# A change to a kernel

A Trainium2 kernel in raw Bass. Each change is traced through the code before it is run; then its result is given, and at the end why.

## The inputs

From the reference program:

~~~python
D_MODEL = 1024
BATCH = 1
SEQ = 1024
DEPTH = 1
HEAD_DIM = 64
N_HEADS_DIL = 8
N_HEADS_SB = 8
DIL_WIDTH = N_HEADS_DIL * HEAD_DIM
SB_WIDTH = N_HEADS_SB * HEAD_DIM
DIL_PATTERNS = ((128, 1), (512, 4), (2048, 16))
BLOCK = 128
ROPE_THETA = 500000.0
ROPE_DIM = HEAD_DIM // 4
N_MEM = 256
N_HEADS_MEM = 4
MEM_HEAD_DIM = 128
MEM_WIDTH = N_HEADS_MEM * MEM_HEAD_DIM
D_FF = -(-(8 * D_MODEL) // (3 * 256)) * 256
IN_COLS = 3 * DIL_WIDTH + 3 * SB_WIDTH + 2 * D_MODEL
RMS_EPS = 1e-6
MAX_POS_OFFSET = 1024
kernel_name = "hybrid_dilated_stickbreak_gated_block"
_drawn_inputs = setup_inputs
def setup_inputs(seed: int = 0) -> dict:
    key = jax.random.key(seed)
    ks = jax.random.split(key, 20)
    def w(k, shape):
        return jax.random.normal(k, shape, jnp.float32) * (shape[-2] ** -0.5)
    def gain(k, shape):
        return 1.0 + 0.01 * jax.random.normal(k, shape, jnp.float32)
    x = jax.random.normal(ks[0], (BATCH, SEQ, D_MODEL), jnp.float32)
    mem = jax.random.normal(ks[1], (BATCH, N_MEM, D_MODEL), jnp.float32)
    offs = jax.random.randint(ks[2], (BATCH, 1), 0, MAX_POS_OFFSET, dtype=jnp.int32)
    positions = offs + jnp.arange(SEQ, dtype=jnp.int32)[None, :]
    return {
        "x": x,
        "mem": mem,
        "positions": positions,
        "g_mix": gain(ks[3], (DEPTH, D_MODEL)),
        "w_in": w(ks[4], (DEPTH, D_MODEL, IN_COLS)),
        "w_up_a": w(ks[5], (DEPTH, DIL_WIDTH, D_MODEL)),
        "w_up_b": w(ks[6], (DEPTH, SB_WIDTH, D_MODEL)),
        "w_out": w(ks[7], (DEPTH, D_MODEL, D_MODEL)),
        "g_mem_q": gain(ks[8], (DEPTH, D_MODEL)),
        "g_mem_kv": gain(ks[9], (DEPTH, D_MODEL)),
        "w_q_mem": w(ks[10], (DEPTH, D_MODEL, MEM_WIDTH)),
        "w_kv_mem": w(ks[11], (DEPTH, D_MODEL, 2 * MEM_WIDTH)),
        "w_o_mem": w(ks[12], (DEPTH, MEM_WIDTH, D_MODEL)),
        "g_ffn": gain(ks[13], (DEPTH, D_MODEL)),
        "w_ffn_gate": w(ks[14], (DEPTH, D_MODEL, D_FF)),
        "w_ffn_up": w(ks[15], (DEPTH, D_MODEL, D_FF)),
        "w_ffn_down": w(ks[16], (DEPTH, D_FF, D_MODEL)),
        "g_final": gain(ks[17], (D_MODEL,)),
    }
def setup_inputs(seed=0):
    import zlib
    import numpy as np
    out = dict(_drawn_inputs(seed))
    spreads = {}
    factors = {'g_mix': 8.0, 'g_mem_q': 8.0, 'g_mem_kv': 8.0, 'g_ffn': 7.79, 'g_final': 5.751}
    for name, (base, spread) in spreads.items():
        noise = np.random.default_rng([zlib.crc32(name.encode()), seed]).standard_normal(out[name].shape)
        drawn = base * np.exp(spread * noise) if base else spread * noise
        out[name] = __import__('jax').numpy.asarray(drawn.astype(out[name].dtype))
    for name, factor in factors.items():
        out[name] = (out[name] * factor).astype(out[name].dtype)
    return out
~~~

## The kernel

This version passes the check below. Parts that the changes do not touch are left out, as marked.

~~~python
from contextlib import ExitStack
import concourse.bass as bass
from concourse import mybir
ALU = mybir.AluOpType
ACT = mybir.ActivationFunctionType
F32 = mybir.dt.float32
F32R = mybir.dt.float32r
I32 = mybir.dt.int32
AX_X = mybir.AxisListType.X
P = 128
T = 1024
D = 1024
KT = D // P
HALF = 512
NB = T // P
HD = 64
PAIRS = 4
NM = 256
MH = 4
FF = 2816
FPAIRS = FF // P // 2
EPS = 1e-6
EARLY_H = 5
TINY = -1.0e30
NEG_MAX = -3.0e38
TILES_IN = 10
# ... lines 27 to 33 stand in the diff
GROUPS = 2 * FPAIRS
def chunks_of(mixer, blocks):
    return [(mixer, b, c, min(4, b + 1 - c)) for b in blocks for c in reversed(range(0, b + 1, 4))]
CHUNKS = chunks_of("A", range(NB)) + chunks_of("B", reversed(range(NB)))
N_CHUNKS = len(CHUNKS)
# ... lines 39 to 44 left out
def opens(s):
    _, b, c, n = CHUNKS[s]
# ... lines 47 to 73 left out
        self.after = {"dve": [[] for _ in range(SLOTS + 2)], "act": [[] for _ in range(SLOTS + 2)]}
# ... lines 75 to 89 left out
        for (n, half), s in self.end.items():
# ... lines 91 to 94 left out
ROUND = Plan(("KB", "QB", "QA", "KA", "VB", "VA", "G0", "G1", "G2", "G3"),
# ... lines 96 to 107 left out
def blk(n, size=P):
    return slice(n * size, (n + 1) * size)
def build(nc, xT, memT, positions, gains, weights, ident_d, rope_d, bias_d, mask_d, outT):
    with ExitStack() as ctx:
# ... lines 112 to 119 left out
        stage = keep("w_stage", [P, 2, KT * P], F32)
        w_hi = keep("w_hi", [P, 2, KT * P], F32R)
        w_lo = keep("w_lo", [P, 2, KT * P], F32R)
# ... lines 123 to 126 left out
        rms = keep("rms", [P, T], F32)
# ... lines 128 to 133 left out
        def phase(*tensors):
            with ExitStack() as p:
                return [p.enter_context(nc.sbuf_tensor(n, s, d)) for n, s, d in tensors]
# ... lines 137 to 141 left out
        (_, vm_out, _, km_out) = phase(
            ("pad_x", [P, KT // 2, T], F32), ("vm_out", [P, 2, 2, MH * P], F32R),
            ("pad_k", [P, KT, T], F32), ("km_out", [P, 2, MH, NM], F32R))
# ... lines 145 to 159 left out
        o_a = [(oa_first[:, 0, :], oa_first[:, 1, :]), (qkA_q_hi[:], qkA_q_lo[:]), (qkA_k_hi[:], qkA_k_lo[:]),
               (vA_flat[:, blk(0, T)], vA_flat[:, blk(1, T)])]
        def ua(j):
            return (ua_hi if j < LIFT else ua_lo)[:, j % LIFT, :]
        (m_hi, m_lo, _, g_a, g_b, y_a, y_b) = phase(
            ("m_hi", [P, KT, T], F32R), ("m_lo", [P, KT, T], F32R), ("pad_g", [P, EARLY_H * T + HALF], F32),
            ("g_a", [P, 2, T], F32), ("g_b", [P, 2, T], F32),
            ("y_a", [P, 4, HALF], F32), ("y_b", [P, 2, HALF], F32))
        (_, h, sq, q_t) = phase(
            ("pad_m", [P, 2 * KT * T + HALF], F32), ("h", [P, KT, T], F32), ("sq", [P, T], F32), ("q_t", [P, T], F32))
        (qm_hi, qm_lo, km, vm, p_m, pm_hi, pm_lo) = phase(
            ("qm_hi", [P, MH, T], F32R), ("qm_lo", [P, MH, T], F32R),
            ("km", [P, 2, MH, NM], F32R), ("vm", [P, 2, 2, MH * P], F32R),
            ("p_m", [P, 3, 2, NM], F32), ("pm_hi", [P, 2, 2, 2 * P], F32R), ("pm_lo", [P, 2, 2, 2 * P], F32R))
        (left_b, g_f, u_f, snap, left_2, t_raw) = phase(
# ... lines 175 to 182 stand in the diff
                return n_hi[:, r, blk(k, HALF)], n_lo[:, r, blk(k, HALF)]
            if k == 2:
                return left_2[:, r, 0, :], left_2[:, r, 1, :]
            if name in ("A11", "A22"):
                at = blk(name == "A22", HALF)
                return n_hi[:, KT - 1, at], n_lo[:, KT - 1, at]
# ... lines 189 to 197 stand in the diff
            return {"B11": stage[:, 0, 0:HALF], "B21": stage[:, 0, HALF:], "T1": stage[:, 1, 0:HALF],
                    "B12": stage[:, 1, 0:HALF], "B22": stage[:, 1, HALF:]}[name]
        def ring(pos):
            return SLOT[pos] // 2, SLOT[pos] % 2 * HALF
        ps = ctx.enter_context(nc.psum_tensor("ps", [P, 8, HALF], F32))
# ... lines 203 to 206 left out
        w_in_s = [sem("w_stage0_in"), sem("w_stage1_in")]
        w_rounded, w_split, w_begun = sem("w_rounded"), sem("w_split"), sem("w_begun")
        bank_full, bank_free = sem("bank_full"), sem("bank_free")
        act_step, dve_step = sem("act_step"), sem("dve_step")
        squared, summed, mean_full, rms_raw, rms_ready = (
            sem("squared"), sem("summed"), sem("mean_full"), sem("rms_raw"), sem("rms_ready"))
        nhi_ready, nlo_ready = sem("nhi_ready"), sem("nlo_ready")
# ... lines 214 to 235 left out
        ms_full, mx_ready, mp_exp, mr_ready, mp_ready = (
            sem("ms_full"), sem("mx_ready"), sem("mp_exp"), sem("mr_ready"), sem("mp_ready"))
        mt_full, mt_hi, mt_lo, mav_full, om_hi, om_lo = (
            sem("mt_full"), sem("mt_hi"), sem("mt_lo"), sem("mav_full"), sem("om_hi"), sem("om_lo"))
        n21_s, sum_s = sem("n21_s"), sem("sum_s")
# ... lines 241 to 251 left out
        B_GATED = B_ROUND + (PAIRS - 1) * BANKS_ROUND + 2 * len(LAST.names)
# ... lines 253 to 255 left out
        B_QM = B_OUT + 2 * KT
        B_OM = B_QM + 2 * MH
        B_FF = B_OM + 2 * KT
        B_END = B_FF + 2 * KT * (FPAIRS - 1)
        W_MIX = 2 * MH
        W_GATED = W_MIX + PAIRS * TILES_IN
        W_OUT = W_GATED + KT
        W_QM = W_OUT + KT
        W_OM = W_QM + MH
        W_FF = W_OM + KT // 2
        W_DOWN = W_FF + 7 * GROUPS
        W_END = W_DOWN + 2 * (FPAIRS - 1)
        T_DOWN = W_FF + 2 * GROUPS
        assert W_FF % 2 == 0 and T_DOWN + 2 * FPAIRS == N_TILES
        NORM_AT = KT + 3
        POOL_NORMS = ((0, range(4, KT)), (1, range(6, KT)))
        DVE_NORMS = (range(4), range(6))
        def apart(eng):
# ... lines 274 to 283 stand in the diff
        def _(sp):
            sp.dma_start(gain[:], gains).then_inc(const_in, 16)
            sp.dma_start(rope_c[:], rope_d).then_inc(const_in, 16)
            sp.dma_start(pos_i[:], positions.partition_broadcast(P)).then_inc(pos_in, 16)
            sp.dma_start(stage[:, 0, :], weights[0]).then_inc(w_in_s[0], 16)
            for k in range(0, KT, 2):
                sp.dma_start(x_f[:, k, :], xT[k]).then_inc(tile_in[k], 16)
                if k == 0:
                    sp.dma_start(stage[:, 1, :], weights[1]).then_inc(w_in_s[1], 16)
# ... lines 293 to 295 left out
            with sp.Fori(1, W_FF // 2) as i:
                for b in range(2):
                    sp.wait_ge(w_split, i * 2 + (b - 1))
                    src = weights[bass.ds(i * 2 + b, 1), :, :].rearrange("o p n -> p (o n)")
                    sp.dma_start(stage[:, b, :], src).then_inc(w_in_s[b], 16)
# ... lines 301 to 309 left out
            def load_down(t):
                sp.wait_ge(w_split, W_DOWN + t - 1)
                sp.dma_start(stage[:, t % 2, :], weights[T_DOWN + t]).then_inc(w_in_s[t % 2], 16)
            for g in range(GROUPS):
                tile = W_FF + 2 * g
                split_before = W_FF + 7 * (g - 1)
                sp.wait_ge(w_split, split_before + 4 if g else W_FF - 1)
                sp.dma_start(stage[:, 0, 0:HALF], weights[tile][:, 0:HALF]).then_inc(b11_in, 16)
                if g == 0:
                    sp.dma_start(stage[:, 0, HALF:], weights[tile][:, HALF:]).then_inc(b21_in, 16)
                    sp.wait_ge(w_split, W_FF)
                sp.dma_start(stage[:, 1, :], weights[tile + 1]).then_inc(f2_in, 16)
                if g % 2 and g > 1:
                    store_hidden(g // 2 - 1)
                if g:
                    sp.wait_ge(w_split, split_before + 6)
                    sp.wait_ge(t_made, 4 * g)
                    sp.dma_start(stage[:, 0, HALF:], weights[tile][:, HALF:]).then_inc(b21_in, 16)
            sp.wait_ge(w_begun, W_DOWN - 7 + 3)
# ... lines 329 to 332 left out
            sp.wait_ge(w_begun, W_DOWN - 7 + 5)
            load_hidden(1)
            store_hidden(FPAIRS - 1)
            for p in range(1, FPAIRS):
                load_down(2 * p)
                load_down(2 * p + 1)
                if p + 1 < FPAIRS:
                    sp.wait_ge(w_begun, W_DOWN + 2 * p + 1)
# ... lines 341 to 351 left out
        def _(pool):
            def split(b, loaded, tile_free, number):
                pool.wait_ge(w_in_s[b], loaded)
                if tile_free is not None:
                    pool.wait_ge(w_begun, tile_free)
                apart(pool)
                for part in range(2):
                    at = blk(part, HALF)
                    ins = pool.tensor_scalar(w_hi[:, b, at], stage[:, b, at], 1.0, 1.0, ALU.mult, ALU.mult)
                ins.then_inc(w_rounded, 1)
                pool.wait_ge(w_rounded, number)
                for part in range(4):
                    at = blk(part, 2 * P)
                    ins = pool.tensor_tensor(w_lo[:, b, at], stage[:, b, at], w_hi[:, b, at].bitcast(F32), ALU.subtract)
                ins.then_inc(w_split, 1)
            for b in range(2):
                split(b, 16, None, b + 1)
# ... lines 369 to 385 stand in the diff
                    pool.wait_ge(w_rounded, g * 7 + (W_FF + pos + 1))
                    for part in range(2):
                        at = slice(c + part * 2 * P, c + (part + 1) * 2 * P)
                        ins = pool.tensor_tensor(w_lo[:, b, at], right(name)[:, blk(part, 2 * P)],
                                                 w_hi[:, b, at].bitcast(F32), ALU.subtract)
                    ins.then_inc(w_split, 1)
            for part in range(4):
                if part == 0:
                    pool.wait_ge(d_rounded, 1)
                if part == 2:
                    pool.wait_ge(w_rounded, W_DOWN + 1)
                at = blk(part, 2 * P)
                ins = pool.tensor_tensor(w_lo[:, 0, at], stage[:, 0, at], w_hi[:, 0, at].bitcast(F32), ALU.subtract)
            ins.then_inc(w_split, 1)
            split(1, W_FF // 2 * 16 + 16, W_DOWN + 1, W_DOWN + 2)
# ... lines 401 to 403 left out
            for c in range(0, 2 * KT, 2):
                part = rms[:, blk(c // KT, HALF)]
# ... lines 406 to 408 left out
                pool.tensor_tensor(part, part, sq[:, 0:HALF], ALU.add).then_inc(tail_even, 1)
            gained_so_far = 0
            for half, ks in POOL_NORMS:
                pool.wait_ge(rms_ready, 4 + half)
                for k in ks:
# ... lines 414 to 416 left out
                    pool.tensor_tensor(hk, hk, rms[:, blk(half, HALF)], ALU.mult).then_inc(out_ready_p, 1)
        @block.tensor
        def _(pe):
            def passes(bank, units, mv_hi, mv_lo, which, ks, first, last, wait=None):
                n = 0
                total = len(which) * len(ks)
                for p in which:
                    w = w_lo if p == 2 else w_hi
                    mv = mv_lo if p == 1 else mv_hi
                    for k in ks:
                        if wait and p != 2 and k in (ks[0], ks[-1]):
                            made, count = wait[p]
                            pe.wait_ge(made, count + (k == ks[-1]))
                        b, c = units(k)
                        ins = pe.matmul(bank, w[:, b, c:c + P], mv(k), start=(first and n == 0),
                                        stop=(last and n == total - 1))
                        if n == 0:
                            lead = ins
                        n += 1
                return lead, ins
            def begin_tile(number):
                pe.wait_ge(w_split, number)
# ... lines 439 to 449 left out
            for t in range(2 * MH):
# ... lines 451 to 470 left out
                if t < MH:
                    lead, last = passes(ps[:, 2 + t, 0:NM], lambda k: (t % 2, k * P), lambda k: mg_hi[:, k, :],
                                        lambda k: mg_lo[:, k, :], (0, 1, 2), range(KT), True, True)
                    last.then_inc(kv_full, 1)
                else:
                    first = t % 2 == 0
                    for mt in range(2):
                        item = MH + (t - MH) // 2 * 2 + mt
                        n = 0
                        for a, w in ((mg_hi, w_hi), (mg_lo, w_hi), (mg_hi, w_lo)):
                            for k in range(KT // 2):
                                last = pe.matmul(ps[:, 2 + item % 6, 0:NM], a[:, k + (0 if first else KT // 2), blk(mt)],
                                                 w[:, t % 2, blk(k, NM)], start=(first and n == 0),
                                                 stop=(not first and n == 3 * KT // 2 - 1))
                                if mt == 0 and n == 0:
                                    lead = last
# ... lines 487 to 491 left out
            def unit_pass(tile_number, buffer, half, p, banks_read):
# ... lines 493 to 496 left out
                lead, last = product(ps[:, half, :], buffer, half, (p,))
# ... lines 498 to 501 left out
            def up_a(n, half, which, banks_read):
# ... lines 503 to 510 left out
                lead, last = passes(
# ... lines 512 to 520 left out
            def round_(i, plan):
                base = i * N_CHUNKS
                bank = i * BANKS_ROUND + B_ROUND
                def logits(s):
                    m, qb, c, _ = CHUNKS[s]
                    at = slice(c * P, c * P + width(s))
# ... lines 527 to 553 left out
                def attend(s):
                    m, _, c, n = CHUNKS[s]
# ... lines 556 to 580 left out
                for s in range(SLOTS):
# ... lines 582 to 587 left out
                    for name, half, p in plan.fill[s]:
# ... lines 589 to 593 left out
                        elif name[0] == "U":
                            unit = plan.units[name] + half
                            lead, last = up_a(int(name[1]), half, (p,), bank + (unit - 1) if p == 0 else None)
# ... lines 597 to 606 left out
            pe.wait_ge(kv_lo_s, 2 * MH)
            for half in range(2):
                if half:
                    pe.wait_ge(vt_lo_s, half)
                pe.wait_ge(bank_free, B_MIX + 6)
# ... lines 612 to 615 left out
            for n in range(LIFT, KT):
                for half in range(2):
                    c = 2 * (n - LIFT) + half
                    _, last = up_a(n, half, (0, 1, 2), {0: B_GATED - 1, 1: B_GATED}.get(c, B_GATED + c - 3 if c > 3 else None))
                    last.then_inc(bank_full, 1)
            pe.wait_ge(ob_lo_s, KT - LIFT)
            for j in range(KT):
                if j % 2 == 0:
                    begin_tile(W_GATED + KT // 2 + j // 2 + 1)
                for half in range(2):
                    c = 2 * j + half
                    pe.wait_ge(bank_free, B_UP_B + c - 3)
                    lead, last = passes(
# ... lines 629 to 631 left out
                    if j % 2 == 0 and half == 0:
                        lead.then_inc(w_begun, 1)
                    last.then_inc(bank_full, 1)
            with pe.Fori(0, KT // 2) as i:
                for b in range(2):
                    begin_tile(i * 2 + (W_OUT + b + 1))
                    for half in range(2):
                        n = 2 * b + half
                        pe.wait_ge(bank_free, i * 4 + (B_OUT + n - 3))
                        if n == 0:
                            lead, last = product(ps[:, n, :], b, half, (0, 2, 1), m_hi, m_lo,
                                                 ((m_hi_s, 2 * KT - 2), (m_lo_s, 2 * KT - 2)))
                        else:
                            pe.wait_ge(m_lo_s, 2 * KT)
                            lead, last = product(ps[:, n, :], b, half, hi=m_hi, lo=m_lo)
                        if half == 0:
                            lead.then_inc(w_begun, 1)
                        last.then_inc(bank_full, 1)
            def q_pass(t, half, which, wait=None):
                p = which[0]
                if p == 0:
                    if half == 0:
                        begin_tile(W_QM + t + 1)
                    pe.wait_ge(bank_free, B_QM + 2 * t + half - (1 if t else 3))
                lead, last = product(ps[:, half, :], t % 2, half, which, wait=wait)
                if p == 0 and half == 0:
# ... lines 658 to 663 stand in the diff
            q_pass(1, 0, (0, 1, 2))
            pe.wait_ge(bank_free, B_QM)
            pe.wait_ge(kv_in, 64)
            for s in range(MU + 3):
                if s < MU:
                    hd, qp = divmod(s, HU)
                    if qp == 0:
                        pe.wait_ge(qm_lo_s, hd + 1)
                    if s >= 2:
                        pe.wait_ge(mp_exp, s - 1)
                    for j in range(2):
                        for n, (a, b) in enumerate(((qm_hi, 0), (qm_hi, 1), (qm_lo, 0))):
# ... lines 676 to 688 left out
                if 0 <= u < MU:
                    hd = u // HU
# ... lines 691 to 693 left out
                    if u >= 2:
                        pe.wait_ge(om_lo, u - 1)
                    n = 0
                    for a, b in ((0, pm_hi), (0, pm_lo), (1, pm_hi)):
                        for mt in range(2):
                            ins = pe.matmul(ps[:, 6 + u % 2, 0:2 * P], vm[:, a, mt, blk(hd)], b[:, u % 2, mt, :],
                                            start=(n == 0), stop=(n == 5))
                            n += 1
# ... lines 702 to 723 stand in the diff
                        (y, True, False), (z, True, False), (y, False, False), (z, False, True),
                        (y, False, False), (x, True, True), (y, False, True))):
                    name = ("A11", "S1", "S2", "S4", "S3", "A12", "A22")[pos]
                    b, c = ring(pos)
                    pe.wait_ge(w_split, g * 7 + (W_FF + pos + 1))
                    if pos == 0 and not first:
                        pe.wait_ge(c_read, g * 3 - 3)
                    if pos in (2, 3, 4, 6):
                        pe.wait_ge(snapped, g * 4 + {2: 1, 3: 2, 4: 3, 6: 4}[pos])
                    for p, w in enumerate((w_hi, w_hi, w_lo)):
                        for k in range(4):
                            if first and not up and k in (0, 3) and p < 2:
                                made = 7 * k + SPLIT_AS.index(name) + 1 if k else 21
                                pe.wait_ge((nhi_ready, nlo_ready)[p], 2 * KT + made)
                            ins = pe.matmul(ps[:, bank, :], w[:, b, c + k * P:c + (k + 1) * P], left(name, k)[p == 1],
                                            start=(opening and p == 0 and k == 0), stop=(closing and p == 2 and k == 3), skip_group_check=True)
# ... lines 740 to 746 stand in the diff
            with pe.Fori(1, FPAIRS) as i:
                seven(i * 2, False)
                seven(i * 2 + 1, True)
            def down(tile, buffer, start, seam=False):
                for n in range(KT):
                    b = n // 4
                    if n % 4 == 0:
                        begin_tile(tile + (b + 1))
                    for half in range(2):
# ... lines 756 to 758 left out
                        pe.wait_ge(bank_free, start + (c - 3))
                        lead, last = passes(
# ... lines 761 to 763 left out
                        if n % 4 == 0 and half == 0:
                            lead.then_inc(w_begun, 1)
                        last.then_inc(bank_full, 1)
# ... lines 767 to 785 left out
            for c in range(4):
                pe.wait_ge(bank_free, B_END + c - 3)
                lead, _ = last_down(c, (0,), False)
                if c == 0:
                    lead.then_inc(w_begun, 1)
            pe.wait_ge(a_lo_s, 2 * FPAIRS)
            for c in range(2 * KT):
                if c < 4:
                    _, last = last_down(c, (1,), True)
                else:
                    if c == 4:
                        begin_tile(W_END + 2)
                    pe.wait_ge(bank_free, B_END + c - 3)
                    lead, last = last_down(c, range(2), True)
                    if c == 4:
                        lead.then_inc(w_begun, 1)
                last.then_inc(bank_full, 1)
# ... lines 803 to 806 left out
        def _(act):
# ... lines 808 to 816 left out
            def factors(number):
                if number == 1:
                    act.wait_ge(bank_free, B_MIX)
                else:
                    act.wait_ge(rms_raw, number - 1)
                step(act.activation(rms[:], rms[:], ACT.Ln))
                act.activation(rms[:], rms[:], ACT.Exp, scale=-0.5).then_inc(rms_ready, 1)
# ... lines 824 to 993 left out
            def store_o(i, s):
                m, qb, _, _ = CHUNKS[s]
# ... lines 996 to 1059 left out
            def next_operand(j, number, g, banks):
# ... lines 1061 to 1065 left out
                act.activation(nj, hj, ACT.Copy, scale=gj).then_inc(nhi_ready, 1)
                act.wait_ge(summed, number + (KT + 1))
                apart(act)
                act.activation(sq[:], hj, ACT.Square).then_inc(squared, 1)
# ... lines 1070 to 1072 left out
            act.wait_ge(bank_full, B_QM)
# ... lines 1074 to 1077 left out
            def q_round(t):
                act.wait_ge(bank_free, B_QM + 2 * t + 2)
                act.activation(qm_hi[:, t, :], q_t[:], ACT.Copy).then_inc(qm_hi_s, 1)
            q_round(0)
            for s in range(MU + 4):
                if s < MU:
# ... lines 1084 to 1088 left out
                    ins.then_inc(mp_exp, 1)
# ... lines 1090 to 1097 left out
                if 0 <= u < MU:
                    hd, qp = divmod(u, HU)
                    act.wait_ge(mav_full, u + 1)
                    act.activation(qm_hi[:, hd, blk(qp, 2 * P)], ps[:, 6 + u % 2, 0:2 * P], ACT.Copy).then_inc(om_hi, 1)
                if s % HU == 2 and s // HU + 1 < MH:
                    q_round(s // HU + 1)
            def right_hi(g, pos, first=False):
                name = RIGHT[pos]
                if first and pos < 4:
                    act.wait_ge(w_begun, W_FF + pos // 2)
                elif pos < 3:
                    act.wait_ge(w_begun, g * 7 + (W_FF - 7 + pos + 4 + 2))
                elif pos == 3:
                    act.wait_ge(w_begun, g * 7 + (W_FF - 7 + 3 + 2))
                else:
                    act.wait_ge(w_begun, g * 7 + (W_FF + pos - 4 + 2))
                if name[0] == "T":
                    act.wait_ge(t_made, g * 4 + MADE[name])
                else:
                    act.wait_ge({"B11": b11_in, "B21": b21_in, "B22": f2_in}[name], g * 16 + 16)
# ... lines 1118 to 1124 stand in the diff
                act.wait_ge(summed, 2 * KT + 1 + max(0, q - 1))
                act.activation(sq[:, blk(q % 2, HALF)], residual(n, c)[0], ACT.Square).then_inc(squared, 1)
            def left_hi(n, name, c=None):
                hi, _ = left(name, n)
                if c is None:
                    act.wait_ge(sum_s, 4 * n + 1 + ("S1", "S2", "S3", "S4").index(name))
                    act.activation(hi, unrounded(name, n), ACT.Copy).then_inc(nhi_ready, 1)
                else:
# ... lines 1133 to 1162 stand in the diff
                    act.wait_ge(c_read, g * 3 - 1)
                bank = 3 * up + (which == 1)
                act.activation(snap[:, which, :], ps[:, bank, :], ACT.Copy).then_inc(snapped, 1)
            def silu(g, f):
                if f:
                    act.wait_ge(tile1_made, g + 1)
                else:
                    act.wait_ge(c_read, g * 3 + 3)
                act.activation(g_f[:, f, :], g_f[:, f, :], ACT.Silu).then_inc(silu_ready, 1)
            def group(g, up, first=False, ending=False):
                begun = first and not up
# ... lines 1174 to 1191 stand in the diff
                    act.wait_ge(w_begun, W_DOWN - 1)
                    act.activation(w_hi[:, 0, 0:HALF], stage[:, 0, 0:HALF], ACT.Copy).then_inc(d_rounded, 1)
                    hidden_hi(0)
                    act.wait_ge(w_begun, W_DOWN)
# ... lines 1196 to 1210 stand in the diff
                    if f == 0:
                        act.wait_ge(a_in[p % 2], 32 * (p // 2 + 1))
# ... lines 1213 to 1224 stand in the diff
                group(i * 2 + 1, True)
            group(GROUPS - 2, False)
            group(GROUPS - 1, True, ending=True)
            for p in range(1, FPAIRS):
                hidden_hi(p)
            act.preload_act_table_set("natural_log_exp_and_others")
            def last_factors(half):
                act.wait_ge(rms_raw, 3 + half)
                part = rms[:, blk(half, HALF)]
                step(act.activation(part, part, ACT.Ln))
                act.activation(part, part, ACT.Exp, scale=-0.5).then_inc(rms_ready, 1)
            for c in range(2 * KT):
                half, j = divmod(c, KT)
                act.wait_ge(bank_free, B_END + c + 1)
                if c >= 2:
                    act.wait_ge((tail_even, tail_odd)[c % 2], c // 2)
                act.activation(sq[:, blk(c % 2, HALF)], h[:, j, blk(half, HALF)], ACT.Square).then_inc(tail_squared, 1)
# ... lines 1242 to 1252 left out
        def _(dve):
# ... lines 1254 to 1260 left out
            def raw_factors(number):
                dve.wait_ge(mean_full, 2 * number - 2)
                dve.tensor_scalar(rms[:], flat(ps[:, 6:8, :]), EPS, None, ALU.add).then_inc(rms_raw, 1)
            dve.memset(rms[:], 0.0)
            dve.memset(mean_w[:], 1.0 / D).then_inc(summed, 1)
            dve.wait_ge(summed, 1)
            dve.wait_ge(const_in, 32)
            for k in range(KT):
                dve.wait_ge(mg_hi_s, k + 1)
                dve.scalar_tensor_tensor(mg_lo[:, k, :], mem_f[:, k, :], gain[:, G_MEMKV + k:G_MEMKV + k + 1],
                                         mg_hi[:, k, :].bitcast(F32), ALU.mult, ALU.subtract).then_inc(mg_lo_s, 1)
# ... lines 1272 to 1382 left out
            def round_(i, plan, links):
# ... lines 1384 to 1390 left out
                def biased(s):
                    _, qb, c, _ = CHUNKS[s]
                    at = T - (qb + 1) * P + c * P
# ... lines 1394 to 1434 left out
                for s in range(SLOTS + 2):
                    for name, half in plan.read[s]:
                        unit = plan.units[name] + half
                        split = {"KB": 1, "QB": 2, "QA": 3, "KA": 4, "G0": 5 if plan is ROUND else 3,
# ... lines 1439 to 1493 left out
            def gated_half(j, half):
                c = 2 * j + half
                y, at = y_a[:, c % 4, :], blk(half, HALF)
# ... lines 1497 to 1505 left out
            for j in range(LIFT):
                dve.wait_ge(ga_first, j + 1)
                for half in range(2):
                    c = 2 * j + half
                    part = ua(j)[:, blk(half, HALF)]
# ... lines 1511 to 1557 left out
            def q_read(t, half):
# ... lines 1559 to 1561 left out
                dve.wait_ge(bank_full, B_QM + n + 1)
                dve.tensor_tensor(q_t[:, blk(half, HALF)], ps[:, half, :], rms[:, blk(half, HALF)], ALU.mult
                                  ).then_inc(bank_free, 1)
            def q_split(t):
                dve.wait_ge(bank_free, B_QM + 2 * t + 2)
                dve.wait_ge(qm_hi_s, t + 1)
                dve.tensor_tensor(qm_lo[:, t, :], q_t[:], qm_hi[:, t, :].bitcast(F32), ALU.subtract).then_inc(qm_lo_s, 1)
# ... lines 1569 to 1571 left out
            for s in range(MU + 4):
# ... lines 1573 to 1581 left out
                if 0 <= u < MU:
                    c = 2 * (u % 2)
                    dve.wait_ge(mp_exp, u + 1)
# ... lines 1585 to 1591 left out
                if 0 <= u < MU:
                    dve.wait_ge(mt_hi, u + 1)
                    dve.tensor_tensor(pm_lo[:, u % 2, :, :], ps[:, 4 + u % 2, :].rearrange("p (m n) -> p m n", m=2),
                                      pm_hi[:, u % 2, :, :].bitcast(F32), ALU.subtract).then_inc(mt_lo, 1)
                u = s - 3
                if 0 <= u < MU:
                    hd, qp = divmod(u, HU)
                    dve.wait_ge(om_hi, u + 1)
                    dve.tensor_tensor(qm_lo[:, hd, blk(qp, 2 * P)], ps[:, 6 + u % 2, 0:2 * P],
                                      qm_hi[:, hd, blk(qp, 2 * P)].bitcast(F32), ALU.subtract).then_inc(om_lo, 1)
                if t < MH and s % HU == 1:
                    q_read(t, 0)
                if t < MH and s % HU == 2:
# ... lines 1605 to 1611 stand in the diff
                hj, _ = residual(n, c)
# ... lines 1613 to 1619 stand in the diff
            def left_sum(n, name, c, other, op):
                hj, g = residual(n, c)
                dve.wait_ge(bank_free, B_OM + 4 * n + c + 1)
                dve.scalar_tensor_tensor(unrounded(name, n), hj, g, unrounded(other, n), ALU.mult, op).then_inc(sum_s, 1)
            def left_lo(n, name, c=None):
                hi, lo = left(name, n)
                dve.wait_ge(nhi_ready, 2 * KT + 7 * n + SPLIT_AS.index(name) + 1)
                if c is None:
                    ins = dve.tensor_tensor(lo, unrounded(name, n), hi.bitcast(F32), ALU.subtract)
                else:
                    hj, g = residual(n, c)
                    ins = dve.scalar_tensor_tensor(lo, hj, g, hi.bitcast(F32), ALU.mult, ALU.subtract)
                ins.then_inc(nlo_ready, 1)
            def right_sum(g, name, first=False):
                to = right(name)
                if name == "T3":
                    dve.wait_ge(f2_in, g * 16 + 16)
                    if not first:
                        dve.wait_ge(w_split, g * 7 + (W_FF - 7 + 5))
                    ins = dve.tensor_tensor(to, right("B22"), right("B12"), ALU.subtract)
                elif name == "T1":
                    dve.wait_ge(b11_in, g * 16 + 16)
                    ins = dve.tensor_tensor(to, right("B12"), right("B11"), ALU.subtract)
                elif name == "T2":
                    dve.wait_ge(t_made, g * 4 + 1)
                    ins = dve.scalar_tensor_tensor(to, right("T3"), -1.0, right("B11"), ALU.mult, ALU.subtract)
                else:
                    dve.wait_ge(b21_in, g * 16 + 16)
                    dve.wait_ge(t_made, g * 4 + 3)
                    if not first:
                        dve.wait_ge(w_split, g * 7 + W_FF)
# ... lines 1651 to 1680 stand in the diff
                dve.wait_ge(a_hi_s, number + (f + 1))
                dve.tensor_tensor(n_lo[:, at, :], n_lo[:, at, :].bitcast(F32), n_hi[:, at, :].bitcast(F32), ALU.subtract
                                  ).then_inc(a_lo_s, 1)
            def group(g, up, first=False, ending=False):
                y, z, x = (3, 4, 5) if up else (0, 1, 2)
                dst = u_f if up else g_f
                def factor(f, half):
                    return g_f[:, f, blk(half, HALF)] if up else rms[:, blk(half, HALF)]
                def scale(f, half):
                    part = dst[:, f, blk(half, HALF)]
                    return dve.tensor_tensor(part, part, factor(f, half), ALU.mult)
                if up:
                    for f in (1, 0):
                        dve.wait_ge(silu_ready, g + (1 - f))
                        dve.tensor_tensor(g_f[:, f, :], g_f[:, f, :], rms[:], ALU.mult).then_inc(gr_made, 1)
# ... lines 1696 to 1699 left out
                dve.tensor_tensor(dst[:, 1, 0:HALF], snap[:, 2, :], ps[:, z, :], ALU.add).then_inc(c_read, 1)
# ... lines 1701 to 1704 left out
                dve.tensor_tensor(dst[:, 1, HALF:], snap[:, 3, :], snap[:, 1, :], ALU.add).then_inc(c22_made, 1)
# ... lines 1706 to 1719 left out
                dve.tensor_tensor(dst[:, 0, 0:HALF], snap[:, 0, :], ps[:, x, :], ALU.add).then_inc(c_read, 1)
# ... lines 1721 to 1743 left out
            def last_square(c):
                part = snap[:, c // KT, :]
# ... lines 1746 to 1778 left out
def weight_stream(np, w_in, w_up_a, w_up_b, w_out, w_q_mem, w_kv_mem, w_o_mem, w_ffn_gate, w_ffn_up, w_ffn_down):
# ... lines 1780 to 1782 left out
    first, second = (tiles(values[n:n + D // 2], NM) for n in (0, D // 2))
# ... lines 1784 to 1794 left out
    for up, order in ((up_a, (*range(LIFT, KT), *range(LIFT))), (up_b, range(KT))):
# ... lines 1796 to 1847 left out
~~~

## The check

Each version is built for the chip and then run in the instruction-level simulator with its race detector on. The run must end, and the outputs must be finite and agree with the reference within bounds. A version can fail by a data race, a semaphore race, a deadlock, NaN or inf, wrong values, a read of memory that it has not written, or a refusal by the build. The simulator fills memory that was never written with NaN and refuses most reads of bytes that still belong to an earlier tile.

## Change 1, to the kernel above

~~~diff
--- before.py
+++ after.py
@@ -27,7 +27,8 @@
 N_TILES = PAIRS * TILES_IN + KT + KT + MH + 2 * MH + KT // 2 + 6 * FPAIRS
 G_MIX, G_MEMQ, G_MEMKV, G_FFN, G_FINAL = (KT * n for n in range(5))
 LEFT = {"A11": 0, "S1": 1, "S2": 2, "S4": 3, "S3": 4, "A12": 5, "A22": 6}
-SPLIT_AS = ("A22", "S1", "A11", "S2", "S3", "A12", "S4")
+SPLIT_AS = tuple(LEFT)
+QUARTERS = ("A11", "A21", "A22", "A12")
 RIGHT = ("B11", "T1", "T2", "B22", "T3", "B21", "T4")
 SLOT = (0, 1, 2, 3, 0, 1, 2)
 MADE = {"T3": 1, "T1": 2, "T2": 3, "T4": 4}
@@ -175,8 +176,6 @@
             ("left_b", [P, 2, 2, HALF], F32R), ("g_f", [P, 2, T], F32), ("u_f", [P, 2, T], F32),
             ("snap", [P, 4, HALF], F32), ("left_2", [P, 7, 2, HALF], F32R), ("t_raw", [P, 3, HALF], F32))
         (_, left_a) = phase(("pad_l", [P, 25 * T + HALF], F32), ("left_a", [P, 3, 2, HALF], F32R))
-        (_, sum_a) = phase(("pad_s", [P, 25 * T + HALF], F32), ("sum_a", [P, 3, 2, HALF], F32))
-        (sum_b,) = phase(("sum_b", [P, 2, 2, HALF], F32))
         def left(name, k):
             r = LEFT[name]
             if k < 2:
@@ -189,9 +188,7 @@
             t, r = (left_a, int(name[1]) - 1) if name in ("S1", "S2", "S3") else (left_b, int(name == "S4"))
             return t[:, r, 0, :], t[:, r, 1, :]
         def unrounded(name, k):
-            if name == "S4":
-                return sum_b[:, 1, 1, :] if k == 3 else sum_a[:, 0, 0, :]
-            return sum_a[:, int(name[1]) - 1, 1, :]
+            return ps[:, {"S1": 5, "S2": 6, "S3": 4, "S4": 7}[name], :]
         def right(name):
             if name in ("T2", "T3", "T4"):
                 return t_raw[:, int(name[1]) - 2, :]
@@ -274,10 +271,12 @@
             eng.nop(nofuse=True)
         HU = NB // 2
         MU = MH * HU
-        Q_PASSES = {HU * (t - 1) + slot: [(t, n // 3, n % 3) for n in ns]
-                    for t in range(2, MH) for slot, ns in enumerate(((0, 1, 2), (3, 4, 5)))}
+        Q_PASSES = {HU * (t - 2) + 2 + slot: [(t, n // 3, n % 3) for n in ns]
+                    for t in range(2, MH) for slot, ns in enumerate(((0,), (1, 2), (3,), (4, 5)))}
         Q_PASSES[0] = [(1, 1, 0), (1, 1, 1)]
         Q_PASSES[1] = [(1, 1, 2)]
+        OM_PARTS = {11: (0, range(2)), 12: (1, range(2)), 15: (0, range(2, 3)), 16: (1, range(2, 3)),
+                    17: (2, range(3)), 18: (3, range(3))}
         KEYS_AT = (4, 5, 7)
         block = ctx.enter_context(nc.Block())
         @block.sync
@@ -369,17 +368,12 @@
             with pool.Fori(1, W_FF // 2 - 1) as i:
                 for b in range(2):
                     split(b, i * 16 + 16, i * 2 + b, i * 2 + (b + 1))
-            def add_square(q):
-                part = rms[:, blk(1 - q % 4 // 2, HALF)]
-                pool.wait_ge(squared, 2 * KT + q + 1)
-                pool.wait_ge(summed, 2 * KT + q + 1)
-                pool.tensor_tensor(part, part, sq[:, blk(q % 2, HALF)], ALU.add).then_inc(summed, 1)
-            split(0, W_FF // 2 * 16, W_FF - 2, W_FF - 1)
-            for q in range(2):
-                add_square(q)
-            split(1, W_FF // 2 * 16, W_FF - 1, W_FF)
-            for q in range(2, 6):
-                add_square(q)
+            for b in range(2):
+                pool.wait_ge(w_rounded, W_FF - 1 + b)
+                for part in range(4):
+                    at = blk(part, 2 * P)
+                    ins = pool.tensor_tensor(w_lo[:, b, at], stage[:, b, at], w_hi[:, b, at].bitcast(F32), ALU.subtract)
+                ins.then_inc(w_split, 1)
             with pool.Fori(0, GROUPS) as g:
                 for pos, name in enumerate(RIGHT):
                     b, c = ring(pos)
@@ -658,6 +652,12 @@
                     lead.then_inc(w_begun, 1)
                 if len(which) == 3 or p == 2:
                     last.then_inc(bank_full, 1)
+            def om_unit(n, c, heads, first, last):
+                half = c in (1, 2)
+                return passes(
+                    ps[:, c, :], lambda k: (n % 2, (4 * (c // 2) + k) * P),
+                    lambda k: qm_hi[:, k, blk(half, HALF)], lambda k: qm_lo[:, k, blk(half, HALF)],
+                    (0, 1, 2), heads, first, last)
             q_pass(0, 0, (0, 2, 1), ((nhi_ready, 2 * KT - 1), (nlo_ready, 2 * KT - 1)))
             mean(2 * KT + 1)
             q_pass(0, 1, (0, 1, 2))
@@ -702,22 +702,28 @@
                     ins.then_inc(mav_full, 1)
                 for t, half, p in Q_PASSES.get(s, ()):
                     q_pass(t, half, (p,))
-            pe.wait_ge(bank_free, B_OM)
+                if s in OM_PARTS:
+                    c, heads = OM_PARTS[s]
+                    if s == min(OM_PARTS):
+                        begin_tile(W_OM + 1)
+                        pe.wait_ge(bank_free, B_OM)
+                    pe.wait_ge(om_lo, HU * heads[-1] + HU)
+                    if c >= 2:
+                        pe.wait_ge(mp_exp, MU)
+                    lead, _ = om_unit(0, c, heads, heads[0] == 0, False)
+                    if s == min(OM_PARTS):
+                        lead.then_inc(w_begun, 1)
             pe.wait_ge(om_lo, MU)
-            with pe.Fori(0, KT // 4) as i:
-                for b in range(2):
-                    begin_tile(i * 2 + (W_OM + b + 1))
-                    for c in range(4):
-                        n = 4 * b + c
-                        half = 1 - c // 2
-                        pe.wait_ge(bank_free, i * 8 + (B_OM + n - 3))
-                        lead, last = passes(
-                            ps[:, n % 4, :], lambda k: (b, (4 * (c % 2) + k) * P),
-                            lambda k: qm_hi[:, k, blk(half, HALF)], lambda k: qm_lo[:, k, blk(half, HALF)],
-                            (0, 1, 2), range(4), True, True)
-                        if c == 0:
-                            lead.then_inc(w_begun, 1)
-                        last.then_inc(bank_full, 1)
+            for n in range(KT // 2):
+                if n:
+                    begin_tile(W_OM + n + 1)
+                for c in range(4):
+                    if n:
+                        pe.wait_ge(bank_free, B_OM + 4 * n + c - 3)
+                    lead, last = om_unit(n, c, range(4) if n else range(MH - 1, MH), n > 0, True)
+                    if n and c == 0:
+                        lead.then_inc(w_begun, 1)
+                    last.then_inc(bank_full, 1)
             def seven(g, up, first=False):
                 y, z, x = (3, 4, 5) if up else (0, 1, 2)
                 for pos, (bank, opening, closing) in enumerate((
@@ -740,7 +746,7 @@
                             if p == 0 and k == 0:
                                 ins.then_inc(w_begun, 1)
                     ins.then_inc(prod, 1)
-                    if first and not up and pos == 4:
+                    if first and up and pos == 1:
                         mean(4 * KT + 1)
             seven(0, False, True)
             seven(1, True, True)
@@ -1118,7 +1124,7 @@
                 b, c = ring(pos)
                 act.activation(w_hi[:, b, c:c + HALF], right(name), ACT.Copy).then_inc(w_rounded, 1)
             def residual(n, c):
-                j, half = n + 4 * (c % 2), 1 - c // 2
+                j, half = n + 4 * (c // 2), c in (1, 2)
                 return h[:, j, blk(half, HALF)], gain[:, G_FFN + j:G_FFN + j + 1]
             def square(n, c):
                 q = 4 * n + c
@@ -1133,30 +1139,26 @@
                     act.wait_ge(bank_free, B_OM + 4 * n + c + 1)
                     src, g = residual(n, c)
                     act.activation(hi, src, ACT.Copy, scale=g).then_inc(nhi_ready, 1)
+            def om_weights(b):
+                act.wait_ge(w_in_s[b], W_FF // 2 * 16)
+                act.wait_ge(w_begun, W_FF - 2 + b)
+                act.activation(w_hi[:, b, :], stage[:, b, :], ACT.Copy).then_inc(w_rounded, 1)
             for n in range(4):
-                src, g = residual(n, 0)
-                act.wait_ge(bank_free, B_OM + 4 * n + 1)
+                left_hi(n, "A11", 0)
+                src, g = residual(n, 1)
+                act.wait_ge(bank_free, B_OM + 4 * n + 2)
                 act.activation(unrounded("S3", n), src, ACT.Copy, scale=g).then_inc(n21_s, 1)
-                if n == 1:
-                    square(0, 0)
-                    square(0, 1)
+                if n in (1, 2):
+                    om_weights(n - 1)
+                left_hi(n, "S1")
+                left_hi(n, "S2")
+                left_hi(n, "S4")
+                left_hi(n, "S3")
+                left_hi(n, "A12", 3)
+                left_hi(n, "A22", 2)
                 if n == 3:
                     right_hi(0, 0, True)
-                left_hi(n, "A22", 1)
-                left_hi(n, "S1")
-                if n == 3:
                     right_hi(0, 1, True)
-                left_hi(n, "A11", 2)
-                left_hi(n, "S2")
-                left_hi(n, "S3")
-                left_hi(n, "A12", 3)
-                left_hi(n, "S4")
-                if n == 1:
-                    square(0, 2)
-                    square(0, 3)
-                if n == 2:
-                    square(1, 0)
-                    square(1, 1)
             def snapshot(g, up, which, pos, first=False):
                 act.wait_ge(prod, g * 7 + (pos + 1))
                 if which == 0 and not first:
@@ -1174,18 +1176,18 @@
                 snapshot(g, up, 0, 0, begun)
                 right_hi(g, 4)
                 if begun:
-                    square(2, 2)
-                    square(2, 3)
+                    for c in range(4):
+                        square(1, c)
                 snapshot(g, up, 1, 1)
                 right_hi(g, 5)
                 if begun:
-                    square(3, 0)
-                    square(3, 1)
+                    for c in range(4):
+                        square(2, c)
                 snapshot(g, up, 2, 2)
                 right_hi(g, 6)
                 if begun:
-                    square(3, 2)
-                    square(3, 3)
+                    for c in range(4):
+                        square(3, c)
                 snapshot(g, up, 3, 4)
                 if ending:
                     act.wait_ge(w_in_s[0], W_FF // 2 * 16 + 16)
@@ -1196,15 +1198,12 @@
                     act.activation(w_hi[:, 0, HALF:], stage[:, 0, HALF:], ACT.Copy).then_inc(w_rounded, 1)
                     return
                 right_hi(g + 1, 0)
-                if begun:
-                    factors(3)
-                    act.preload_act_table(ACT.Silu)
                 right_hi(g + 1, 1)
-                if not up:
+                if not up and not begun:
                     silu(g, 1)
                 right_hi(g + 1, 2)
                 right_hi(g + 1, 3)
-                if not up:
+                if not up and not begun:
                     silu(g, 0)
             def hidden_hi(p):
                 for f in range(2):
@@ -1213,12 +1212,16 @@
                     at = 2 * (p % 2) + f
                     act.activation(n_hi[:, at, :], n_lo[:, at, :].bitcast(F32), ACT.Copy).then_inc(a_hi_s, 1)
             right_hi(0, 2, True)
-            square(1, 2)
-            square(1, 3)
+            square(0, 0)
+            square(0, 1)
             right_hi(0, 3, True)
-            square(2, 0)
-            square(2, 1)
+            square(0, 2)
+            square(0, 3)
             group(0, False, True)
+            factors(3)
+            act.preload_act_table(ACT.Silu)
+            silu(0, 1)
+            silu(0, 0)
             group(1, True, True)
             with act.Fori(1, FPAIRS - 1) as i:
                 group(i * 2, False)
@@ -1605,7 +1608,7 @@
                     q_split(t)
             step(dve.memset(rms[:], 0.0))
             def residual(n, c):
-                j, half = n + 4 * (c % 2), 1 - c // 2
+                j, half = n + 4 * (c // 2), c in (1, 2)
                 return h[:, j, blk(half, HALF)], gain[:, G_FFN + j:G_FFN + j + 1]
             def grow(n, c):
                 dve.wait_ge(bank_full, B_OM + 4 * n + c + 1)
@@ -1613,7 +1616,7 @@
                 dve.tensor_tensor(hj, ps[:, c, :], hj, ALU.add).then_inc(bank_free, 1)
             def add_square(n, c):
                 q = 4 * n + c
-                part = rms[:, blk(1 - c // 2, HALF)]
+                part = rms[:, blk(c in (1, 2), HALF)]
                 dve.wait_ge(squared, 2 * KT + q + 1)
                 dve.wait_ge(summed, 2 * KT + q + 1)
                 dve.tensor_tensor(part, part, sq[:, blk(q % 2, HALF)], ALU.add).then_inc(summed, 1)
@@ -1651,30 +1654,30 @@
                     ins = dve.tensor_tensor(to, right("B21"), right("T2"), ALU.add)
                 ins.then_inc(t_made, 1)
             for n in range(4):
-                grow(n, 0)
-                grow(n, 1)
-                dve.wait_ge(n21_s, n + 1)
-                left_sum(n, "S1", 1, "S3", ALU.add)
                 if n == 3:
                     for name in ("T3", "T1", "T2"):
                         right_sum(0, name, True)
+                grow(n, 0)
+                grow(n, 1)
+                left_lo(n, "A11", 0)
                 grow(n, 2)
+                dve.wait_ge(n21_s, n + 1)
+                left_sum(n, "S1", 2, "S3", ALU.add)
                 dve.wait_ge(sum_s, 4 * n + 1)
-                left_sum(n, "S2", 2, "S1", ALU.subtract)
-                left_sum(n, "S3", 2, "S3", ALU.subtract)
-                left_lo(n, "A22", 1)
+                left_sum(n, "S2", 0, "S1", ALU.subtract)
+                left_sum(n, "S3", 0, "S3", ALU.subtract)
                 left_lo(n, "S1")
+                left_lo(n, "S2")
                 grow(n, 3)
                 dve.wait_ge(sum_s, 4 * n + 2)
                 left_sum(n, "S4", 3, "S2", ALU.add)
-                left_lo(n, "A11", 2)
-                left_lo(n, "S2")
+                left_lo(n, "S4")
                 left_lo(n, "S3")
                 left_lo(n, "A12", 3)
-                left_lo(n, "S4")
+                left_lo(n, "A22", 2)
             right_sum(0, "T4", True)
-            for n in (1, 2, 3):
-                for c in range(2 if n == 1 else 0, 4):
+            for n in range(4):
+                for c in range(4):
                     add_square(n, c)
             def hidden_lo(number, buffer, f):
                 at = 2 * buffer + f
~~~

### Trace

1. Hunks in order.
- Constants: `SPLIT_AS = tuple(LEFT)`; `QUARTERS` is new.
- `sum_a` and `sum_b` go; `unrounded` becomes PSUM banks 5, 6, 4, 7 for S1, S2, S3, S4.
- `Q_PASSES` moves earlier; `OM_PARTS` is new.
- Pool: the last two OM tiles keep only the low half, and `add_square` goes.
- PE: `om_unit`, partial OM products inside the memory loop, an unrolled OM loop, and `mean(4 * KT + 1)` moved to group 1, pos 1.
- ACT: new quarter order, `om_weights`, moved squares, and `factors(3)` plus the first silus after `group(0)`.
- DVE: new `residual`, order of sums, and all 16 square additions.

2. Do the quarters still mean the same? Before, c0..c3 were (n, half 1), (n+4, half 1), (n, half 0), (n+4, half 0), with A22 = c1, A11 = c2, A12 = c3. Now `n + 4 * (c // 2), c in (1, 2)` gives c0 = A11, c1 = A21, c2 = A22, c3 = A12. `om_unit` takes weight block `4 * (c // 2) + k` and the same half. S1 = c2 + A21, S2 = c0 - S1, S3 = c0 - A21, S4 = c3 + S2: the old formulas. The Boolean half gives integer slices.

3. Counts. ACT rounds A11, S1, S2, S4, S3, A12, A22; DVE subtracts in that order; PE uses it too. `SPLIT_AS.index` matches all three. For n=3 the PE waits are 2*KT+22 through 2*KT+28. Sums are made S1, S2, S3, S4, matching ACT's tuple for `sum_s`.

4. Q passes, HU=4. t=2 runs at s=2..5, t=3 at s=6..9; keys 0 and 1 stay distinct. At s=6, t=3 half 0 waits for `B_QM + 5`, the read of t=2 half 0. The visible DVE condition is `s % HU == 1`; the assignment of `t` is left out, though `q_round(s // HU + 1)` on ACT pairs with t=2 at s=5. That read comes one trip earlier, so no printed wait closes a cycle.

5. OM parts. s=11 and 12 put heads 0,1 in banks 0,1; s=15,16 add head 2; s=17,18 put heads 0..2 in banks 2,3. For s=11, `om_lo` 8 is u=7, which DVE makes at s=10. For s=15, `om_lo` 12 is u=11, DVE s=14. Banks 0,1 wait for `bank_free, B_OM`, all Q reads. Banks 2,3 wait for `mp_exp, MU`, the last exponentials; the logits bank expression is left out, but the two-deep `mp_exp, s - 1` wait agrees with two banks. Head 3 closes each product after the loop. Only the first part has start set, so the written bits survive.

6. Weights. `W_OM` = `W_FF - 4`, so n=0..3 alternate buffers 0,1. Pool's Fori covers n=0,1. For n=2, ACT waits `w_begun >= W_FF - 2`, meaning n=1 has begun and n=0's matmuls are over. That beginning needed `w_split` W_FF-2, so Pool's increments to `w_rounded` precede ACT's. For n=3, `w_begun >= W_FF - 1` implies Pool passed W_FF-1. Then `right_hi(0, 0, True)` waits for W_FF begun, which implies split W_FF. Does moving the increment to ACT make a semaphore race? This chain orders both writers. The removed `w_in_s` and `w_begun` waits on Pool are carried through `w_rounded`.

7. DVE now makes T3, T1, T2 before `grow(3, 0)`. T3 needs `f2_in`, hence split W_FF, hence `om_weights(1)` at ACT n=2, after `bank_free` 10. DVE's n=2 work is already issued, so this ends. `t_raw` lies over `pm_lo` at words 15360..15872; the memory loop is over because the OM banks were grown only after it.

8. Other aliases: `left_b` covers `qm_hi` heads 0 and 1. It is first written for n=3 S4 or A12, after `grow(3, 3)`, which follows every OM product. `left_2` covers `km`, `vm` and `p_m`, all dead by n=2. `seven(0)` opens bank 0 with only 21 splits waited, but its `w_split` needs `right_hi(0, 0)`, issued after all of ACT's n=3 quarters; `grow(3, 3)` is thus done.

9. PSUM operands: each DVE instruction has one PSUM tensor input, the other being `h` or `hi` in SBUF; all writes are fp32. Bank 4 is rewritten by ACT for n+1 after `bank_free` 4(n+1)+2, which DVE issues after `left_lo(n, "S3")`; the Trainium skill's PSUM page gives VectorE a strict FIFO queue. Banks 4..7 are free of memory work by `om_lo, MU`. The up group's banks 3,4,5 open after `seven(0)` waited for all 28 low parts.

10. Is there an overlap in one bank? After `sum_s` 4n+1, ACT's `left_hi(n, "S1")` reads bank 5 while DVE's `left_sum(n, "S2", 0, "S1", ...)` also reads bank 5. No wait orders them. The Trainium skill's "PSUM bank collisions raise a hardware error" counts reads against reads. On silicon this is a hazard. Both only read, so values have no ordering conflict; whether the simulator's detector objects to two reads is not shown. S2's read for S4 is closed, since `left_lo(n, "S2")` comes first with its `nhi_ready` wait.

11. Squares: q runs 0..15 on both ACT and DVE, `sq` alternates by q%2, and ACT waits for `summed` 2*KT+q, for q=0 for 2*KT+1. DVE reaches the additions after T4, which needs only `b21_in` and `t_made` 3. Pool no longer adds, so its increments of `summed` do not mix with DVE's.

12. Mean at group 1 pos 1 needs `right_hi(1, 0)` and `(1, 1)`. ACT issues those before `factors(3)`, and `right_hi(1, 2)` needs group 1 pos 0 begun and T2 made. T1 and T2 of group 1 must come before DVE's raw factors; those DVE lines are left out, so no hang is derivable. Banks 6,7 are free: `summed` at its full count follows all sums. Silu for f=1, then f=0, still meets `silu_ready` in order.

13. Counts, aliases and quarter algebra close. The riskiest access is the paired read of bank 5 in step 10; only its being read against read closes it for a race check. The second doubt is the unseen DVE place of `raw_factors(3)`. The forecast is a narrow pass, with a bank conflict as the most likely failure.

Verdict before the run: it passes the check (chance of passing: 56 in 100).

### Result

The version failed with a data race.

~~~text
PsumBankConflict: PSUM bank conflict (core 0): DVE READ(ps) and the earlier Activation READ(ps) both use PSUM bank 5, partitions 0-31, and nothing orders them: the earlier instruction is Activation instruction #952 and engine DVE is only synchronized with Activation instructions through #951.
Prior Instruction I-7013 : ACT Activation wait:S[sum_s]>=1 out=[dt.float32r@n_hi_set+1024:[[8192, 128], [1, 512]]] in=[dt.float32@ps_set+2560:[[4096, 128], [1, 512]], 0, 1, 0] func=ActivationFunctionType.Copy  update:S[nhi_ready]++1
Current Instruction I-9404 : DVE TensorScalarPtr wait:S[bank_free]>=139 out=[dt.float32@ps_set+3072:[[4096, 128], [1, 512]]] in=[dt.float32@h_set:[[8192, 128], [1, 512]], dt.float32@gain_set+24:[[40, 128], [1, 1]], dt.float32@ps_set+2560:[[4096, 128], [1, 512]]] op0=AluOpType.mult reverse0=False op1=AluOpType.subtract reverse1=False apply_transpose=False is_tensor_scalar_addr=False is_scalar_tensor_tensor=True is_tensor_tensor_scan=False negate_second_output=False  update:S[sum_s]++1
~~~

## Trying a fix

Step 10 found it: Activation #952 (I-7013) is `left_hi(n, "S1")`, DVE's I-9404 the S2 sum, both reading `ps_set+2560`, bank 5. Synchronization through #951 misses that read. S2 must follow S1's `nhi_ready`; `left_lo(n, "S1")` already waits for it, so it goes first.

~~~diff
--- before.py
+++ after.py
@@ -1665,7 +1665,7 @@
                 left_sum(n, "S1", 2, "S3", ALU.add)
                 dve.wait_ge(sum_s, 4 * n + 1)
+                left_lo(n, "S1")
                 left_sum(n, "S2", 0, "S1", ALU.subtract)
                 left_sum(n, "S3", 0, "S3", ALU.subtract)
-                left_lo(n, "S1")
                 left_lo(n, "S2")
                 grow(n, 3)
~~~

`left_lo(n, "S1")` waits for the ACT read of bank 5, so the S2 sum behind it is ordered too. ACT's S1 needs only `sum_s` 4n+1, so no cycle arises, and the orders of `nlo_ready` and `sum_s` stay. Banks 4, 6 and 7 already have such waits. The main remaining risk is the unprinted place of `raw_factors(3)`: before T1 of group 1 it would deadlock with the moved mean. A pass is more likely than not. Chance of passing: 72 in 100.

The patched version passed the check.

The run confirms the order at this pair and shows no second fault; the patched version was not run on a chip. The patch cures the fault, giving up the overlap of ACT's S1 rounding with the S2 and S3 sums; no bank rule made S3, in bank 4, wait, but the count of `sum_s` keeps it behind S2. "ACT's S1 needs only `sum_s` 4n+1" omits `om_weights(n - 1)`, queued ahead of it at n=1 and 2; its waits close no cycle.

## Why change 1 failed

Accesses by two engines to one PSUM bank and the same 32-partition quadrant must be ordered, reads included. The Trainium skill's page "PSUM — Partial Sum Buffer" reports ScalarE-read with VectorE-read colliding on 20 of 20 executes, mostly with wrong data, so the fault is real on a chip if the two overlap. Before the change the same two reads went to `sum_a` in SBUF, where no PSUM bank rule applies.

The trace in hindsight. Step 10 found the pair and cited the skill's rule, then left open whether the simulator objects. Step 13 turned that doubt into a closing reason: "only its being read against read closes it for a race check". Nothing printed supports that exemption, and the check's failure list names a data race. Step 10's remark that the values have no ordering conflict holds for either order of the reads, but not for their overlap on a chip, where colliding readers mostly get wrong data. Since one `sum_s` value, 4n+1, releases both reads, the finding should have decided the forecast.

Step 8 is short: `left_2` spans words 8192 to 15360, so it also covers `pm_hi` and part of `pm_lo`. Both are dead by n=2, so the conclusion holds. The second doubt, the place of `raw_factors(3)`, caused no failure: the patched version keeps the moved mean and ran to the end. Step 12 is too strict in naming T2 there: by the printed waits only T3 and T1 of group 1 must come before `raw_factors(3)`.

To carry over. When a change moves an intermediate from SBUF to PSUM, check every pair of accesses by two different engines to its bank and quadrant, TensorE's writes and two reads included, for a wait or a chain of waits that orders them.
